# A change to a kernel

A Trainium2 kernel in raw Bass. Each change is traced through the code before it is run; then its result is given, and at the end why.

## The inputs

From the reference program:

~~~python
D_MODEL = 1024
BATCH = 1
SEQ = 256
DEPTH = 2
HEAD_DIM = 64
ROPE_THETA = 10000.0
A_Q_HEADS = 8
A_KV_HEADS = 2
A_WINDOW = 128
A_BLOCK = 128
B_Q_HEADS = 8
B_Q_RANK = 256
B_IDX_HEADS = 8
B_IDX_DIM = HEAD_DIM
B_TOPK_MAX = 256
B_QBLOCK = 128
C_HEADS = 16
C_BLOCK = 256
C_TOPK = 3
C_QCHUNK = 16
D_FF = 4 * D_MODEL
N_EVEN = (DEPTH + 1) // 2
N_ODD = DEPTH // 2
DN_ALPHA = (2 * DEPTH) ** 0.25
DN_BETA = (8 * DEPTH) ** -0.25
LN_EPS = 1e-5
RMS_EPS = 1e-6
AB_WIDTHS = (A_Q_HEADS * HEAD_DIM, A_KV_HEADS * HEAD_DIM, A_KV_HEADS * HEAD_DIM,
             B_Q_RANK, HEAD_DIM, HEAD_DIM, B_IDX_DIM, B_IDX_HEADS)
AB_IN_WIDTH = sum(AB_WIDTHS)
AB_MIX_WIDTH = (A_Q_HEADS + B_Q_HEADS) * HEAD_DIM
C_WIDTH = C_HEADS * HEAD_DIM
N_A_LAYERS = DEPTH // 2
N_B_LAYERS = DEPTH - N_A_LAYERS
HGRN_EXPAND = 128
HGRN_HEADS = D_MODEL // HGRN_EXPAND
HGRN_DK = HGRN_EXPAND
HGRN_DV = D_MODEL // HGRN_HEADS
HGRN_CHUNK = 64
MLA_HEADS = 16
MLA_NOPE = 128
MLA_ROPE = 64
MLA_V = 128
def setup_inputs(seed=0):
    out = dict(first_inputs(seed))
    for name, value in second_inputs(seed + 1).items():
        if name != "x":
            out[name + "_2"] = value
    return out
def setup_inputs(seed=0):
    import zlib
    import numpy as np
    out = dict(_drawn_inputs(seed))
    spreads = {}
    factors = {'ab_q_norm': 8.0,
     'ab_sinks': 6.295,
     'hgrn_norm_2': 3.351,
     'hgrn_g_norm_2': 4.693,
     'mla_norm_2': 8.0,
     'mla_q_norm_2': 8.0,
     'kv_in_norm_2': 8.0,
     'kv_norm_2': 8.0,
     'final_norm_2': 8.807,
     'mlp_norm_2': 4.258}
    for name, (base, spread) in spreads.items():
        noise = np.random.default_rng([zlib.crc32(name.encode()), seed]).standard_normal(out[name].shape)
        drawn = base * np.exp(spread * noise) if base else spread * noise
        out[name] = __import__('jax').numpy.asarray(drawn.astype(out[name].dtype))
    for name, factor in factors.items():
        out[name] = (out[name] * factor).astype(out[name].dtype)
    return out
~~~

## The kernel

This version passes the check below. Parts that the changes do not touch are left out, as marked.

~~~python
import math
import concourse.bass as bass
from concourse import mybir
from contextlib import ExitStack
D = 1024
SEQ = 256
P = 128
TT = SEQ // P
KT = D // P
HD = 64
D_FF = 4 * D
HEADS_A, KV_A, HEADS_B, HEADS_C = 8, 2, 8, 16
# ... lines 13 to 15 left out
MLA_HEADS, NOPE, ROPE = 16, 128, 64
# ... lines 17 to 41 left out
LEVELS = 8
# ... lines 43 to 55 left out
HTF = 0
# ... lines 57 to 62 left out
def two_block_kernel(nc, stream, ada_w, ada_b, x, x_t, pos, cols, ln_g, ln_b, sinks, g_norm, final_norm,
# ... lines 64 to 67 left out
    AX = mybir.AxisListType
    ctx = ExitStack()
    with ctx:
# ... lines 71 to 77 left out
        X = sb("X", [P, TT, D])
# ... lines 79 to 81 left out
        A = sb("A", [P, ARENA])
# ... lines 83 to 107 left out
        mx, nb, sm, sk, ri = (sb(x_, [P, 4, 2]) for x_ in ("mx", "nb", "sm", "sk", "ri"))
        banks = ctx.enter_context(nc.psum_tensor("banks", [P, 8, 512], f32))
        B = [banks[:, i, :] for i in range(8)]
# ... lines 111 to 128 left out
        start_bias = X[0:1, :, :].rearrange("p t d -> p (t d)")
# ... lines 130 to 133 left out
        gate_bufs = [((0, 2), X[:, :, :].rearrange("p t d -> p (t d)")), ((2, 5), arena(ADAW, 3 * D)),
# ... lines 135 to 202 left out
        (consts_ready, bias_col, c_exp, ang_ready, trig_done, ada_used, gate_used, acc_zero, ada_col, col_ready, gate_ps, gate_read, turn_f,
         turn_ps, roped, s_done, max_done, exp_done, t_done, pt_done, pv_done, o_done) = map(sem, (
            "consts_ready", "bias_col", "c_exp", "ang_ready", "trig_done", "ada_used", "gate_used", "acc_zero", "ada_col", "col_ready", "gate_ps",
            "gate_read", "turn_f", "turn_ps", "roped", "s_done", "max_done", "exp_done", "t_done", "pt_done", "pv_done",
            "o_done"))
        (ix_ps, ix_relu, ix_used, chosen, e_done, silu_done, lb_in, lb_exp, lv_ps, lv_used, s01_done, ho_ps, ho_sq, ho_read, sq_done, half_ready, staged, o_ready,
         out_ready, stored, duo_scores, duo_max, duo_exp, duo_diag, duo_turned, duo_probs, duo_out, duo_hi, duo_ready) = map(sem, (
            "ix_ps", "ix_relu", "ix_used", "chosen", "e_done", "silu_done", "lb_in", "lb_exp", "lv_ps", "lv_used", "s01_done",
            "ho_ps", "ho_sq", "ho_read", "sq_done", "half_ready", "staged", "o_ready", "out_ready", "stored", "duo_scores", "duo_max",
            "duo_exp", "duo_diag", "duo_turned", "duo_probs", "duo_out", "duo_hi", "duo_ready"))
        C_T = {"cq_ab": (R_lo[:, 4:6, :], R_lo[:, 6:8, :]), "cq": (hT_hi[:, 4:6, :], hT_lo[:, 4:6, :]),
               "ckv": (hT_hi[:, 6:8, :], hT_lo[:, 6:8, :])}
        def duo(g):
            buf = [A[:, HTF + 768 * (g % 2) + 384 * e:][:, 0:384] for e in range(2)]
            if g < 8:
                kv = g // 2
                v = [[A[:, AB_TOK + 256 * t + (64 * kv if g < 4 else 128):][:, 0:64] for t in range(TT)]] * 2
                diag = [A[:, AB_TMP + 512 * (g % 2) + 256 * e:][:, 0:256] for e in range(2)]
                q, k, mask, units = ((g, 4 + kv, "band", (AB + 1, AB + 2, AB + 5 + kv)) if g < 4 else
                                     (4 + g, 6, "chosen", (AB + 1, AB + 3, AB + 4)))
                return dict(q=tile_at(AB_QK, q), k=tile_at(AB_QK, k), v=v, p=buf, diag=diag, mask=mask, units=units,
                            bank=4 if g % 2 == 0 else 0, to=[t_[:, g, :] for t_ in (hT_hi, hT_lo)])
            c, j = g - 8, (g - 8) // 2
            v = [[A[:, C_V + D * t + 128 * c + 64 * e:][:, 0:64] for t in range(TT)] for e in range(2)]
            q, k = tile_at(C_QK, 4 * j + c % 2), tile_at(C_QK, 4 * j + 2 + c % 2)
            return dict(q=q, k=k, v=v, p=buf, diag=[q, k], mask="causal", units=(CU + j, CU + 4 + 2 * j, CU + 5 + 2 * j),
                        bank=0 if c >= 5 else 4, to=[t_[:, c, :] for t_ in (R_hi, R_lo)])
        def fill_bank(u, i):
            return {HG: 4, HG + 1: 5}.get(u, i % 2)
        def head(n):
            pp = A[:, HTF + 384 * (n % 2):][:, 0:384], A[:, HTF + 768 + 384 * (n % 2):][:, 0:384]
            return dict(qk=[(tile_at(L_QN, n), tile_at(L_KN, n), 0, NOPE),
                            (tile_at(L_QR, n // 2), tile_at(L_KR, 0), 64 * (n % 2), ROPE)],
                        v=[A[:, L_V + 2 * D * t + 128 * n:][:, 0:128] for t in range(TT)], o=tile_at(L_QN, n), pp=pp,
# ... lines 237 to 242 stand in the diff
                   "la": [tile_at(L_QN, j) for j in range(8)], "lb": [tile_at(L_QN, 8 + j) for j in range(8)]}
        STAGE = {"hg": (HTF, HTF + 512), "la": (TURNED, TURNED), "lb": (HTF, HTF + 512)}
        TURN_TO = {"ab": (hT_hi, hT_lo), "c": (R_hi, R_lo), "hg": (R_hi, R_lo), "la": (R_hi, R_lo),
                   "lb": (hT_hi, hT_lo)}
        ATT_SCALE, MLA_SCALE = HD ** -0.5, (NOPE + ROPE) ** -0.5
        def fills(u, form, src, reader, dsts):
            return [("fill", u, i, len(dsts), form, src, reader, d) for i, d in enumerate(dsts)]
        LAG, DUO_LAG = 3, 2
        def whole(s_, k):
            return [("ada", s_, k, part) for part in range(SUMS[s_])]
        def turn_pair(name, j):
            return [("turn", name, j)]
        def rest(u):
            return [("rest", u)]
        def downs(u0, groups, after=None, tiles=range(TT), held_low=()):
            s, n_ = [], len(groups)
            for j, g in enumerate(groups):
                if j < n_ - 2:
                    s += [("down", u0 + j, g, j == 0, tiles)] + (after or {}).get(j, [])
                    s += [] if j in held_low else rest(u0 + j + SLOTS)
            return s + [("last", u0 + n_ - 2, groups[-2:])]
        def ab_steps():
            cq = A[:, AB_CQ:AB_CQ + 512]
            s = rest(1) + rest(2) + fills(AB, "N", "h", "plain", [two(cq)]) + [("norm2", cq, AB)]
            s += fills(AB + 1, "N", "h", "plain", [two(A[:, AB_TOK:AB_TOK + 512])]) + rest(3) + [("angles",)]
            s += fills(AB + 2, "T", "h", "rope", [AB_TMP])
            s += [("turn2", cq, COL["ab_q"], "cq_ab", 0)] + rest(AB + 4)
            s += fills(AB + 3, "T", "h", "rope", [AB_TMP]) + [("trig",)]
            rope = lambda tile: [("rope", AB_TMP, TURNED, AB_QK + 256 * tile, 512)]
            s += rope(4) + [("gate_sum", 0, 5, 6, 0, 1)] + rest(AB + 5)
            f = fills(AB + 4, "T", "cq_ab", "rope", [AB_TMP] * 4)
            s += [f[0]] + rope(6) + rest(AB + 6) + [("gate_sum", 4, 2, 3), f[1]] + rope(12) + [("gate_sum", 6, 4, 7), f[2]]
            s += rope(14) + rest(AB + 7) + [f[3]] + rope(8) + [("gate0",)]
            s += fills(AB + 5, "T", "h", "rope", [AB_TMP]) + rope(10)
# ... lines 277 to 347 left out
        def mla_steps():
# ... lines 349 to 368 left out
            for n in range(MLA_HEADS + LAG):
                s += [("head", n)]
# ... lines 371 to 464 left out
        def _(pe):
# ... lines 466 to 475 left out
            def mm3(o, lh, ll, rh, rl, start, stop):
                pe.matmul(o, lh, rh, start=start, stop=False, skip_group_check=True)
                pe.matmul(o, lh, rl, start=False, stop=False, skip_group_check=True)
                return pe.matmul(o, ll, rh, start=False, stop=stop, skip_group_check=True)
# ... lines 480 to 483 left out
            def fill(u, part, parts, form, src, reader):
# ... lines 485 to 488 left out
                bank = B[b]
                if u not in led:
# ... lines 491 to 496 left out
                    if form == "W":
                        t, h = part // 2, part % 2
                        for k in range(kts):
                            last = mm3(bank[:, :], hh[:, k, P * t:P * t + P], hl[:, k, P * t:P * t + P],
                                       wh[:, k, 512 * h:512 * h + 512], wl[:, k, 512 * h:512 * h + 512], k == 0,
                                       k == kts - 1)
                    else:
                        for a in range(1 if form == "Th" else 2):
                            o = bank[:, 256 * a:256 * a + 256]
# ... lines 506 to 652 left out
            def duo_qk(g):
                d = duo(g)
                all_of(d["units"])
                before = max((i for i in range(g) if duo(i)["bank"] == d["bank"]), default=None)
                if before is not None:
                    pe.wait_ge(duo_exp, 2 * before + 2)
                if d["bank"] == 0:
# ... lines 660 to 662 left out
                for t in range(TT):
                    for e in range(2):
                        r = slice(64 * e, 64 * e + 64)
                        pe.matmul(B[d["bank"] + e][:, P * t:P * t + P * (t + 1)], d["q"][r, P * t:P * t + P],
                                  d["k"][r, 0:P * (t + 1)], start=t == 0, stop=False, skip_group_check=True)
                for e in range(2):
                    if d["mask"] == "causal":
                        o = B[d["bank"] + e].rearrange("p (a b) -> p a b", b=256)[:, :, 0:P]
                        m = causal_b[:, :].unsqueeze(1).to_broadcast([P, 2, P])
                    else:
                        o, m = B[d["bank"] + e][:, 0:384], (band_b if d["mask"] == "band" else chosen_b)[:, :]
                    last = pe.matmul(o, ident_b[:, :], m, start=False, stop=True, skip_group_check=True)
# ... lines 675 to 685 left out
            def duo_pv(g):
# ... lines 687 to 692 left out
                for t in range(TT):
                    for e in range(2):
                        m = pe.matmul(B[3][64 * e:64 * e + 64, P * t:256], d["v"][e][t],
                                      d["p"][e][:, 0:256] if t == 0 else d["p"][e][:, 256:384], start=t == 0, stop=t == 1,
                                      skip_group_check=True)
# ... lines 698 to 702 left out
            def group_x(b, t, j, by_vector=False):
                pe.wait_ge(y_read, n["y"] + (2 * t + j if n["turned"] == "hg" else 2 * j + t) + 1)
                group(b, [X[:, t, P * f:P * f + P] for f in range(4 * j, 4 * j + 4)], by_vector)
# ... lines 706 to 723 left out
                    group_x(4, 1, 0)
            def qk_pair(k):
                heads = [head(k), head(k + 1)]
                at = 4 if k % 4 == 0 else 2
                for h in heads:
                    all_of(h["units"])
                if at == 2:
                    for b in (2, 3):
                        claim(b)
                        held[b] = (exp_done, k + b - 1)
                elif k >= 4:
                    pe.wait_ge(exp_done, k - 2)
                part = lambda e, t: B[at + e][:, 0:128] if t == 0 else B[at + e][:, 128:384]
                for e in range(2):
                    for t in range(TT):
                        q, kk, _, _ = heads[e]["qk"][0]
                        pe.matmul(part(e, t), q[:, P * t:P * t + P], kk[:, 0:P * (t + 1)], start=t == 0, stop=False,
                                  skip_group_check=True)
                for t in range(TT):
                    for e in range(2):
                        q, kk, off, w = heads[e]["qk"][1]
                        pe.matmul(part(e, t), q[off:off + w, P * t:P * t + P], kk[off:off + w, 0:P * (t + 1)], start=False,
                                  stop=False, skip_group_check=True)
                for e in range(2):
                    pe.matmul(B[at + e].rearrange("p (a b) -> p a b", b=256)[:, :, 0:P], ident_b[:, :],
                              causal_b[:, :].unsqueeze(1).to_broadcast([P, 2, P]), start=False, stop=True,
                              skip_group_check=True).then_inc(s_done, 1)
            def turn_probs(k):
                pe.wait_ge(exp_done, k + 1)
                if k >= 1:
                    pe.wait_ge(pt_done, k)
                for i in range(3):
                    m = pe.transpose(B[6][:, P * i:P * i + P], head(k)["pp"][0][:, P * i:P * i + P], ident[:, :])
                m.then_inc(t_done, 1)
# ... lines 758 to 769 stand in the diff
                def up(k, kp, u, s):
                    first = isinstance(k, int) and k < 2
                    if first:
                        claim((f0 + kp) % 2)
                    else:
                        pe.wait_ge(u_sum, k + (PAIRS * m - 1))
                    pe.wait_ge(lo_done, u + 1)
                    wh = w_hi[:, s, :].rearrange("p (k n) -> p k n", k=KT)
                    wl = w_lo[:, s, :].rearrange("p (k n) -> p k n", k=KT)
                    late = isinstance(k, int) and k == 0 and m >= 2
                    order = [(a, kt) for a in range(2) for kt in range(KT)]
                    if late:
                        order = [(a, kt) for half in range(2) for a in range(2) for kt in range(4 * half, 4 * half + 4)]
                    if not first:
                        for kt in range(KT):
                            for a in range(2):
                                pe.matmul(two(B[2 * kp + a]), wh[:, kt, P * a:P * a + P], hT[:, :, kt, :], start=kt == 0,
                                          stop=False, skip_group_check=True)
                            for a in range(2):
                                last = pe.matmul(B[2 * kp + a][:, 0:256], wl[:, kt, P * a:P * a + P], hT_hi[:, kt, :],
                                                 start=False, stop=kt == KT - 1, skip_group_check=True)
                        last.then_inc(unit_done, 1)
                        return
                    for a, kt in order:
                        if isinstance(k, int) and k == 0 and a == 0 and kt % 4 == 0:
                            pe.wait_ge(pair_ready, n["pair"] - (0 if kt or m == 2 else 2 if m < 2 else 1))
                        if late and (a, kt) == (1, 0):
                            group_x(2, 1, 1, True)
                            n["y"] += 2 * TT
                        last = mm3(B[(f0 + kp) % 2][:, 256 * a:256 * a + 256],
                                   wh[:, kt, P * a:P * a + P], wl[:, kt, P * a:P * a + P],
                                   hT_hi[:, kt, :], hT_lo[:, kt, :], kt == 0 and not (late and a), kt == KT - 1)
                    last.then_inc(unit_done, 1)
                def dn(k, kp, u, s, first=False):
                    pe.wait_ge(lo_done, u + 1)
# ... lines 805 to 839 left out
            def bias_rows(b, row, n_):
                for q in range(n_):
                    m = pe.matmul(B[b][32 * q:32 * q + 32, :], ones[0:1, 0:32], row[0:1, 512 * q:512 * q + 512], start=True,
                                  stop=False, skip_group_check=True)
                return m
            def slice_rows(b, q0, k, w):
                for q in range(2):
                    at = 32 * (q0 + q)
                    m = pe.matmul(B[b][at:at + 32, :], silu_c[:, k:k + 1].to_broadcast([P, 32]), w[:, 512 * q:512 * q + 512], start=False,
                                  stop=k == KT - 1, skip_group_check=True)
                return m
            def row_columns(s_):
                pe.wait_ge(row_ready, {0: 1, 1: 3}[s_])
                for j in range(4):
                    for q in range(4):
                        r = slice(32 * q, 32 * q + 1)
                        m = pe.matmul(B[q][:, j:j + 1], mod_rows[s_][r, P * j:P * j + P], ones[r, 0:1], start=True, stop=True,
                                      skip_group_check=True)
# ... lines 858 to 860 left out
            def columns(s_):
                claim(3)
                pe.wait_ge(ada_used, adas_before(s_, KT))
                for j in range(2 * KT):
                    m = pe.matmul(B[3][:, j:j + 1], ada_acc[:, P * j:P * j + P], ones[:, 0:1], start=True, stop=True,
                                  skip_group_check=True)
# ... lines 867 to 883 left out
            for step in STEPS:
# ... lines 885 to 903 left out
                elif kind == "gate_sum":
# ... lines 905 to 907 left out
                    for i, k in enumerate(a[1:]):
                        for h in range(2):
                            m = pe.matmul(B[row_bank["gate"]][32 * h:32 * h + 32, :],
                                          silu_c[:, k:k + 1].to_broadcast([P, 32]), gate_w[k][:, 512 * h:512 * h + 512], start=False, stop=a[0] + i == KT - 1, skip_group_check=True)
# ... lines 912 to 926 left out
                elif kind == "rope":
# ... lines 928 to 934 left out
                    if w == 256:
                        pe.wait_ge(scale_ready, 1)
                        turn = pe.matmul(B[2][:, 256:512], ones[:, :], A[:, L_DIAG:L_DIAG + 256], start=True, stop=True,
                                         skip_group_check=True)
# ... lines 939 to 992 left out
                elif kind == "head":
# ... lines 994 to 996 left out
                    if k < MLA_HEADS and k % 2 == 0:
                        qk_pair(k)
                    if 0 <= k - 2 < MLA_HEADS:
                        turn_probs(k - 2)
                    if 0 <= k - 3 < MLA_HEADS:
                        pv(k - 3)
                elif kind == "turn":
                    name, j = a
                    tiles = O_TILES[name]
                    pe.wait_ge(o_done, {"la": 2 + 2 * j, "lb": 10 + 2 * j}[name])
# ... lines 1007 to 1009 left out
                elif kind in ("down", "last"):
                    u, g = a[0], a[1]
                    if kind == "down" and a[2]:
# ... lines 1013 to 1015 left out
                        if n["turned"] == "la":
                            pe.wait_ge(o_done, MLA_HEADS)
# ... lines 1018 to 1047 left out
                elif kind == "level":
                    l = a[0]
                    for g in range(2):
# ... lines 1051 to 1056 left out
                        for h in range(4 * g, 4 * g + 4):
                            for t in range(TT):
# ... lines 1059 to 1061 left out
                                bank = B[6 + g] if l == LEVELS else B[4 + 2 * g + i // 4]
                                tq = 1 if l == LEVELS else t
                                m = pe.matmul(bank[:, P * (i % 4):P * (i % 4) + P], tile_at(H_K, h)[:, P * t:P * t + P],
                                              tile_at(H_Q, h)[:, P * tq:P * tq + P], start=True, stop=True)
                        m.then_inc(lv_ps, 1)
                elif kind == "hg_out":
# ... lines 1068 to 1074 left out
                    for h in range(HG_HEADS):
                        o = B[4 + 2 * t + h // 4][:, P * (h % 4):P * (h % 4) + P]
                        if t == 1:
                            pe.matmul(o, A[:, H_S01 + P * h:H_S01 + P * h + P], v[:, 0, P * h:P * h + P], start=True,
                                      stop=False, skip_group_check=True)
                        m = pe.matmul(o, A[:, H_ST + 256 * h + P * t:H_ST + 256 * h + P * t + P],
                                      v[:, t, P * h:P * h + P], start=t == 0, stop=True, skip_group_check=True)
# ... lines 1082 to 1095 left out
        def _(act):
            n = dict(fill=0, rope=0, pair=0, rstd=0, e=0, x=0, part=0, gates=0)
            def hi(u, s, k):
# ... lines 1099 to 1101 left out
                act.activation(w_hi[:, s, :], raw[:, s, :], ACT.Copy).then_inc(hi_done, 1)
# ... lines 1103 to 1116 left out
            def normalise(t, rms):
# ... lines 1118 to 1121 left out
                act.activation(N[:, t, c], X[:, t, c], ACT.Identity, scale=rstd[:, t:t + 1], bias=bias).then_inc(n_ready, 1)
# ... lines 1123 to 1128 left out
            def duo_exps(g, e):
                d, b = duo(g), 2 * (g % 2)
                p = d["p"][e]
                if g < 4:
                    act.activation(sk[:, b:b + 2, e], nb[:, b:b + 2, e], ACT.Exp, bias=sink_r[:, 2 * g + e:2 * g + e + 1])
                for t in range(TT):
                    c = slice(P * t, P * t + P * (t + 1))
                    ins = act.activation(p[:, c], B[d["bank"] + e][:, c], ACT.Exp, bias=nb[:, b + t, e:e + 1],
                                         scale=ATT_SCALE, accum_out=sm[:, b + t, e:e + 1])
                ins.then_inc(duo_exp, 1)
            def duo_copies(g):
                for e in range(2):
                    act.wait_ge(duo_turned, 2 * g + e + 1)
                    act.activation(duo(g)["p"][e], B[6 + e][:, 0:384], ACT.Copy).then_inc(duo_probs, 1)
            def duo_high(g):
                act.wait_ge(duo_out, g + 1)
                act.activation(duo(g)["to"][0], B[3][:, 0:256], ACT.Copy).then_inc(duo_hi, 1)
# ... lines 1146 to 1161 left out
            def mlp(m, u0, s_ada, s_gate):
                f0 = n["fill"]
                def relu(k, kp, u):
# ... lines 1165 to 1170 left out
                    act.activation(two(u_f[:, kp, :]), banks[:, 2 * kp:2 * kp + 2, 256:512], ACT.Copy).then_inc(fill_read, 1)
# ... lines 1172 to 1216 left out
            def row_out(s_):
                r = slice(0, 64 if s_ == "gate" else P)
                act.activation(mod_rows[s_][r, :], B[row_bank[s_]][r, :], ACT.Copy).then_inc(row_ready, 1)
# ... lines 1220 to 1231 left out
            for step in STEPS:
# ... lines 1233 to 1252 left out
                elif kind in ("gate", "gate0"):
# ... lines 1254 to 1257 left out
                    if n["gates"] == 1:
                        act.dma_start(X[:, :, :], x.rearrange("(t p) d -> p t d", p=P)).then_inc(ld_x, 16)
# ... lines 1260 to 1278 left out
                elif kind == "fill":
# ... lines 1280 to 1285 left out
                    bank = B[fill_bank(u, n["fill"])]
# ... lines 1287 to 1289 left out
                    if reader == "value":
                        act.wait_ge(token_root, 1)
                        for t in range(TT):
                            ins = act.activation(dst[:, t, :], bank[:, 256 * t:256 * t + 256], ACT.Identity,
                                                 scale=rstd[:, 2 + t:3 + t], bias=zero8[:, 0:1])
                        ins.then_inc(fill_read, 1)
                    elif reader == "plain":
                        if len(dst.shape) == 3:
                            act.activation(dst, two(bank[:, :]), ACT.Copy).then_inc(fill_read, 1)
                        else:
                            act.activation(dst, bank[:, :], ACT.Copy).then_inc(fill_read, 1)
                    elif reader == "rope":
# ... lines 1302 to 1305 left out
                        act.activation(A[:, dst + 512 * (r % 2):][:, 0:w], bank[:, 0:w], ACT.Copy).then_inc(turn_f, 1)
                        n["rope"] += 1
                    else:
# ... lines 1309 to 1311 left out
                        if reader == "gate":
                            for t in range(TT):
                                y = bank[:, 256 * t:256 * t + 256]
# ... lines 1315 to 1337 left out
                        act.wait_ge(pair_ready, n["pair"])
                    for i in range(4):
                        ins = act.activation(A[:, L_SECOND[j] + P * i:][:, 0:P], B[4 + j][:, P * i:P * i + P], ACT.Identity,
                                             scale=SECOND[0][:, 4 * j + i:4 * j + i + 1], bias=zero8[:, 0:1])
                    ins.then_inc(second_f, 1)
                elif kind == "ada" and a[1] + 1 < KT:
                    load_ada(a[0], a[1] + 1, a[2])
                elif kind == "index":
                    h = a[0]
                    act.wait_ge(ix_ps, h + 1)
                    if h >= 2:
                        act.wait_ge(ix_used, h - 1)
                    act.activation(A[:, AB_IX + 384 * (h % 2):][:, 0:384], B[4 + h % 2][:, 0:384],
                                   ACT.Relu).then_inc(ix_relu, 1)
                elif kind == "duo":
                    g, first, last = a
                    if g < last:
                        duo_begin(g, first)
                        duo_exps(g, 0)
                    if first <= g - 2 < last:
                        duo_high(g - 2)
                    if first <= g - 1 < last:
                        duo_copies(g - 1)
                    if g < last:
                        duo_exps(g, 1)
                elif kind == "exps":
                    duo_begin(a[0], 8)
                    for e in range(2):
                        duo_exps(a[0], e)
                elif kind in ("spread", "turned"):
                    duo_copies(a[0])
                elif kind == "collect":
                    duo_high(a[0])
                elif kind == "ahead":
# ... lines 1372 to 1377 stand in the diff
                            act.wait_ge(pair_ready, n["pair"])
                        if k >= 2:
                            act.wait_ge(t_done, k - 1)
                        if k >= 4:
                            act.wait_ge(o_done, k - 3)
                        bank, pb = head_bank(k), head(k)["pp"][0]
                        act.activation(pb[:, 0:128], bank[:, 0:128], ACT.Exp, bias=nb[:, k % 4, 0:1], scale=MLA_SCALE,
# ... lines 1385 to 1395 stand in the diff
                    if j >= 2:
                        act.wait_ge(pair_ready, n["pair"] - 2)
                    elif j == 0:
                        act.wait_ge(pair_ready, n["pair"] - 1)
                        act.wait_ge(roped, n["rope"])
                    act.wait_ge(pair_turned, n["pair"] - 4)
                    at = STAGE[name][j % 2]
                    act.activation(A[:, at:at + 512], B[turn_bank(name, j)][:, :], ACT.Copy).then_inc(pair_f, 1)
                elif kind == "rows":
                    act.wait_ge(duo_out, 8 * a[0] + 8)
                    load_rows(*a)
                elif kind == "final_row":
                    act.wait_ge(pair_turned, n["pair"] - 4)
                    act.dma_start(rows[:, 0, :], final_norm.partition_broadcast(P)).then_inc(ld_fn, 16)
                elif kind == "down":
                    ahead(a[0])
                elif kind == "bound":
                    b, what, last_unit, scales, second, _ = a
                    rms = b >= 4
                    act.wait_ge(pair_ready, n["pair"])
                    def square(t):
                        if what == "lnrms":
                            act.wait_ge(x_ready, TT * n["x"] + t + 1)
                        for h in range(2):
                            if what != "lnrms":
                                act.wait_ge(y_read, 4 * b + 2 * t + h + 1)
                            c = slice(512 * h, 512 * h + 512)
                            ins = act.activation(N[:, t, c], X[:, t, c], ACT.Square, accum_out=ss[:, t, h:h + 1])
                        ins.then_inc(sq_done, 1)
                    if b == 5:
                        act.wait_ge(second_read, 1)
                        turned(2, 0, *scales)
                        turned(3, 1, *scales)
                        square(0)
# ... lines 1430 to 1489 left out
                elif kind == "token_row":
                    act.wait_ge(token_spread, 1)
                    act.activation(A[:, H_SCALE:H_SCALE + 256], B[2][:, 0:256], ACT.Copy).then_inc(token_row, 1)
# ... lines 1493 to 1501 left out
                elif kind == "level" and a[0] == LEVELS:
                    for g in range(2):
                        act.wait_ge(lv_ps, 2 * LEVELS + g + 1)
                        act.activation(A[:, H_S01 + 512 * g:H_S01 + 512 * g + 512], B[6 + g][:, :],
                                       ACT.Copy).then_inc(s01_done, 1)
# ... lines 1507 to 1516 left out
                elif kind == "turn_tile":
                    t = a[0]
                    for j in range(2):
                        n["pair"] += 1
                        act.wait_ge(pair_turned, n["pair"] - 4)
                        act.activation(hTf[:, 4 * j:4 * j + 4, P * t:P * t + P],
                                       B[2 * t + j][:, :].rearrange("p (k s) -> p k s", k=4), ACT.Copy).then_inc(pair_f, 1)
# ... lines 1524 to 1552 left out
        def _(v):
            n = dict(step=0, fill=0, plain=0, rope=0, pair=0, e=0, z=0, row=0, n=0, gates=0, x=0, y=0, sq=0, root=0, out=0, half=0, f=0, staged=0, u={})
            def link(ins):
                n["step"] += 1
                ins.then_inc(v_step, 1)
                v.wait_ge(v_step, n["step"])
# ... lines 1559 to 1582 left out
            def affine(t):
# ... lines 1584 to 1586 left out
                link(v.tensor_tensor(X[:, t, :], N[:, t, :], rows[:, 0, :], ALU.mult))
                v.tensor_tensor(X[:, t, :], X[:, t, :], rows[:, 1, :], ALU.add).then_inc(x_ready, 1)
# ... lines 1589 to 1622 left out
            def mlp(m, u0, s_ada, s_gate):
# ... lines 1624 to 1670 left out
                if m >= 2:
                    n["step"] = st + 4
                    for t in range(TT):
# ... lines 1674 to 1677 left out
                        link(v.reciprocal(nmr[:, t:t + 1], ve[:, t:t + 1]))
# ... lines 1679 to 1707 left out
            def duo_maxima(g):
                b, at = 2 * (g % 2), duo(g)["bank"]
                v.wait_ge(duo_scores, g + 1)
                for t in range(TT):
                    ins = v.reduce_max(mx[:, b + t, :], banks[:, at:at + 2, P * t:P * t + P * (t + 1)], AX.X)
                link(ins)
                if g < 4:
                    sinks_n = sink_n[:, 2 * g:2 * g + 2].unsqueeze(1).to_broadcast([P, TT, 2])
                    v.scalar_tensor_tensor(out=nb[:, b:b + 2, :], in0=mx[:, b:b + 2, :], scalar=-ATT_SCALE, in1=sinks_n,
                                           op0=ALU.mult, op1=ALU.min).then_inc(duo_max, 1)
                else:
                    v.tensor_scalar(nb[:, b:b + 2, :], mx[:, b:b + 2, :], -ATT_SCALE, None, ALU.mult).then_inc(duo_max, 1)
            def duo_diagonal(g, e):
                b = 2 * (g % 2)
                v.wait_ge(duo_exp, 2 * g + e + 1)
                if g < 4:
                    link(v.tensor_tensor(sm[:, b:b + 2, e], sm[:, b:b + 2, e], sk[:, b:b + 2, e], ALU.add))
                link(v.reciprocal(ri[:, b:b + 2, e], sm[:, b:b + 2, e]))
                for t in range(TT):
                    ins = v.tensor_scalar(duo(g)["diag"][e][:, P * t:P * t + P], ident[:, :], ri[:, b + t, e:e + 1], None,
                                          ALU.mult)
                ins.then_inc(duo_diag, 1)
            def duo_low(g):
                hi, lo = duo(g)["to"]
                v.wait_ge(duo_hi, g + 1)
                v.tensor_tensor(lo, B[3][:, 0:256], hi, ALU.subtract).then_inc(duo_ready, 1)
            def bend(reader, dst):
                i = n["e"]
                e = A[:, H_E + 512 * (i % 2):][:, 0:512]
                n["e"] += 1
                v.wait_ge(e_done, n["e"])
                if reader == "silu":
                    v.scalar_tensor_tensor(out=dst, in0=e, scalar=1.0, in1=dst, op0=ALU.add, op1=ALU.mult).then_inc(silu_done, 1)
                elif reader == "gate":
                    link(v.scalar_tensor_tensor(out=dst, in0=two(e), scalar=1.0, in1=dst, op0=ALU.add, op1=ALU.mult))
                    if i == 8:
                        v.wait_ge(ld_gn, 16)
                    g4 = dst.rearrange("p t (h v) -> p t h v", v=P)
                    gb = gn_r.unsqueeze(1).unsqueeze(1).to_broadcast([P, TT, 2, P])
                    v.tensor_tensor(g4, g4, gb, ALU.mult).then_inc(silu_done, 1)
                else:
                    f, k = A[:, H_F + 512 * dst:][:, 0:512], A[:, H_K + 512 * dst:][:, 0:512]
                    for q in range(2):
                        c, m = slice(256 * q, 256 * q + 256), 2 * dst + q
                        (link if q else mark)(v.tensor_scalar(
                            f[:, c], e[:, c], lb_c[:, 1, m:m + 1], lb_c[:, 0, m:m + 1], ALU.mult, ALU.add))
                    v.tensor_scalar(k, f, -1.0, 1.0, ALU.mult, ALU.add).then_inc(silu_done, 1)
            def zero_acc():
                v.memset(ada_acc, 0.0).then_inc(acc_zero, 1)
            v.memset(zero8[:, :], 0.0)
            v.memset(ones[:, :], 1.0).then_inc(consts_ready, 1)
            v.wait_ge(c_exp, 1)
            link(v.tensor_scalar(tmp_c[:, 0, :], silu_c[:, :], 1.0, None, ALU.add))
            link(v.reciprocal(tmp_c[:, 1, :], tmp_c[:, 0, :]))
            v.tensor_tensor(silu_c[:, :], tmp_c[:, 1, :], vec[:, 0:KT], ALU.mult).then_inc(silu_ready, 1)
            def angles():
                ang, cs = angle_tiles[0], angle_tiles[1]
                v.wait_ge(ld_pos, 32)
                link(v.tensor_copy(cs, ang.bitcast(mybir.dt.int32)))
                link(v.tensor_scalar(ang, cs, rc[:, 0:1], None, ALU.mult))
                for i, quarter in enumerate((0.0, 0.25)):
                    r = angle_tiles[2 + i]
                    link(v.tensor_scalar(cs, ang, 1.0 / TWO_PI, quarter, ALU.mult, ALU.add))
                    link(v.tensor_scalar(cs, cs, ROUNDER, None, ALU.add))
                    link(v.tensor_scalar(cs, cs, ROUNDER, None, ALU.subtract))
                    link(v.tensor_copy(r, ang))
                    for part in TWO_PI_PARTS:
                        link(v.scalar_tensor_tensor(out=r, in0=cs, scalar=-part, in1=r, op0=ALU.mult, op1=ALU.add))
                    if quarter:
                        link(v.tensor_scalar(r, r, TWO_PI / 4, None, ALU.add))
                    link(v.tensor_scalar(r, r, PI_BELOW, -PI_BELOW, ALU.min, ALU.max))
                v.wait_ge(ld_sink, 16)
                mark(v.tensor_scalar(sink_n, sink_r[:, :], -1.0, None, ALU.mult))
                r = angle_tiles[2]
                v.tensor_scalar(r, r, rc[:, 1:2], None, ALU.mult).then_inc(ang_ready, 1)
            def finish(s):
                v.wait_ge(ada_col, s + 1)
                shift, sc1 = B[3][:, 0:KT], B[3][:, KT:2 * KT]
                by_bank = lambda x_: x_.rearrange("p (b k) -> p b k", b=2) if s < 2 else x_
                if s < 2:
                    shift, sc1 = banks[:, 0:2, 0:4], banks[:, 2:4, 0:4]
                if s == 0:
                    link(v.tensor_scalar(by_bank(sc_c[:, :]), sc1, 1.0, None, ALU.add))
                    v.tensor_copy(by_bank(bi_c[:, :]), shift).then_inc(col_ready, 1)
# ... lines 1792 to 1798 left out
            for step in STEPS:
# ... lines 1800 to 1930 left out
                    if h == IDX_HEADS - 1:
                        for t in range(TT):
                            c = slice(256 * t, 256 * t + P)
                            link(v.tensor_tensor(score[:, c], score[:, c], causal_b[:, :], ALU.add))
                elif kind == "topk":
                    c = [slice(128 * t, 128 + 256 * t) for t in range(TT)]
                    for t in range(TT):
                        (link if t else mark)(v.max(m8[:, t, :], score[:, c[t]]))
                    for t in range(TT):
                        (link if t else mark)(v.match_replace(score[:, c[t]], m8[:, t, :], score[:, c[t]], TAKEN))
                elif kind == "chosen":
                    link(v.tensor_scalar(chosen_b[:, :], score, TAKEN / 2, NEG, ALU.is_gt, ALU.mult))
                    for t in range(TT):
                        c = slice(256 * t, 256 * t + P)
                        ins = v.tensor_tensor(chosen_b[:, c], chosen_b[:, c], causal_b[:, :], ALU.min)
                        if t == 0:
                            link(ins)
                    ins.then_inc(chosen, 1)
                elif kind == "duo":
                    g, first, last = a
                    if first <= g - 1 < last:
                        duo_diagonal(g - 1, 0)
                    if g < last:
                        duo_maxima(g)
                    if first <= g - 1 < last:
                        duo_diagonal(g - 1, 1)
                    if first <= g - 2 < last:
                        duo_low(g - 2)
                elif kind == "score":
                    duo_maxima(a[0])
                elif kind in ("spread", "diag"):
                    for e in range(2):
                        duo_diagonal(a[0], e)
                elif kind == "collect":
                    duo_low(a[0])
                elif kind == "head":
                    k = a[0]
                    for i in (k, k + 1) if k < MLA_HEADS and k % 2 == 0 else ():
                        v.wait_ge(s_done, i + 1)
                        bank = head_bank(i)
                        v.reduce_max(mx[:, i % 4, 0:1], bank[:, 0:128], AX.X)
                        link(v.reduce_max(mx[:, i % 4, 1:2], bank[:, 128:384], AX.X))
                        v.tensor_scalar(nb[:, i % 4, :], mx[:, i % 4, :], -MLA_SCALE, None, ALU.mult).then_inc(max_done, 1)
                    if 0 <= k - 3 < MLA_HEADS:
                        j = k - 3
# ... lines 1976 to 1983 stand in the diff
                    split(two(A[:, at:at + 512]), *(t_[:, c, :] for t_ in TURN_TO[name]))
                elif kind == "bound":
                    b, what, last_unit, _, second, lead = a
                    if b == 0:
                        v.wait_ge(ld_x, 16)
                    if b < 4:
                        v.wait_ge(gate_read, b + 1)
                    def gated(t, h):
                        if (t, h) == (1, 1):
                            v.wait_ge(unit_done, last_unit + 1)
                        else:
                            v.wait_ge(y_done, 3 * b + 2 * t + h + 1)
                        c = slice(512 * h, 512 * h + 512)
                        v.tensor_tensor(N[:, t, c], B[4 + 2 * t + h][:, :], gate_r[:, c], ALU.mult).then_inc(y_read, 1)
                        n["y"] += 1
                    def added(t, h):
                        c = slice(512 * h, 512 * h + 512)
                        v.wait_ge(y_read, n["y"])
                        link(v.scalar_tensor_tensor(out=X[:, t, c], in0=X[:, t, c], scalar=ALPHA, in1=N[:, t, c],
                                                    op0=ALU.mult, op1=ALU.add))
                        (link if h else mark)(v.bn_stats(bn[:, t, h, :], X[:, t, c]))
                    def residual(t, halves=(0, 1)):
                        for h in halves:
                            if b < 4:
                                gated(t, h)
                                added(t, h)
                                continue
                            if (t, h) == (1, 1):
                                v.wait_ge(unit_done, last_unit + 1)
                            else:
                                v.wait_ge(y_done, 3 * b + (t + 2 * h if b == 6 else 2 * t + h) + 1)
                            y, c = B[4 + 2 * t + h], slice(512 * h, 512 * h + 512)
                            if b - 1 in LATE:
                                ins = v.scalar_tensor_tensor(out=X[:, t, c], in0=y[:, :], scalar=nmr[:, t:t + 1], in1=X[:, t, c],
                                                             op0=ALU.mult, op1=ALU.add)
                            else:
                                ins = v.tensor_tensor(X[:, t, c], y[:, :], X[:, t, c], ALU.add)
# ... lines 2021 to 2023 left out
                            if t == 1 and b not in RAW:
                                (link if h else mark)(v.bn_stats(bn[:, t, h, :], X[:, t, c]))
                    def half(rms):
                        v.wait_ge(rstd_ready, n["root"])
                        ins = (v.tensor_scalar(N[:, 1, 0:512], X[:, 1, 0:512], rstd[:, 1:2], None, ALU.mult) if rms else
                               v.tensor_scalar(N[:, 1, 0:512], X[:, 1, 0:512], mv[:, 1, 0:1], rstd[:, 1:2],
# ... lines 2030 to 2032 left out
                    def stage(bank=2, last=True):
# ... lines 2034 to 2040 left out
                        else:
                            ins = v.tensor_tensor(hTf[:, c, q], B[bank][:, :].rearrange("p (k s) -> p k s", k=4),
# ... lines 2043 to 2138 left out
                    if what == "final":
# ... lines 2140 to 2148 left out
                        for h in range(2):
                            c = slice(512 * h, 512 * h + 512)
                            v.scalar_tensor_tensor(out=N[:, 1, c], in0=X[:, 1, c], scalar=rstd[:, 1:2], in1=rows[:, 0, c],
# ... lines 2152 to 2199 left out
                elif kind == "hg_start":
# ... lines 2201 to 2208 left out
                    link(v.reciprocal(tmp_c[:, 1, :], tmp_c[:, 0, :]))
# ... lines 2210 to 2252 left out
                elif kind == "hg_out":
# ... lines 2254 to 2260 left out
                    link(v.reduce_sum(ve[:, c], sq, AX.X))
# ... lines 2262 to 2271 left out
def kernel(**inputs):
# ... lines 2273 to 2295 left out
    uq = g["mla_w_uq_2"][0].reshape(RANK, MLA_HEADS, NOPE + ROPE)
# ... lines 2297 to 2357 left out
~~~

## The check

Each version is built for the chip and then run in the instruction-level simulator with its race detector on. The run must end, and the outputs must be finite and agree with the reference within bounds. A version can fail by a data race, a semaphore race, a deadlock, NaN or inf, wrong values, a read of memory that it has not written, or a refusal by the build. The simulator fills memory that was never written with NaN and refuses most reads of bytes that still belong to an earlier tile. The race detector takes semaphore waits and drains, with what follows from them, as order. Queue order serves between TensorE's matmuls and transposes, except in the row-tile case below; on another engine it does not order a compute instruction's write after an earlier compute instruction's read, whatever the distance. It also counts as data races, when nothing orders them, two engines on one PSUM bank and 32-partition quadrant, reads included; two matmuls from different row tiles of one tiling mode into one bank and quadrant; and two Pool instructions in which different Q7 cores both read or both write the same 16 partitions, the cores being counted from each operand's start partition. A wait on an engine's compute instruction covers its earlier compute instructions. Most reads of SBUF or PSUM bytes last written under another tensor's name are refused, padding included.

## Change 1, to the kernel above

~~~diff
--- before.py
+++ after.py
@@ -237,6 +237,8 @@
                         units=(ML + 1, ML + 4) + ((ML + 3, ML + 5, ML + 6) if n < 8 else (ML + 7, ML + 8, ML + 9)))
         def head_bank(k):
             return B[(4 if k % 4 < 2 else 2) + k % 2]
+        def out_half(k):
+            return B[7][:, 256 * (k % 2):256 * (k % 2) + 256]
         def turn_bank(name, j):
             return j % 2 if name == "la" else j
         O_TILES = {"hg": [tile_at(H_F, j) for j in range(8)],
@@ -758,12 +760,13 @@
             def pv(k):
                 h = head(k)
                 pe.wait_ge(pt_done, k + 1)
-                if k >= 1:
-                    pe.wait_ge(o_done, k)
+                if k >= 2:
+                    pe.wait_ge(o_done, k - 1)
                 pt = h["pp"][1]
-                pe.matmul(B[7][:, 0:P], pt[:, 0:P], h["v"][0], start=True, stop=True, skip_group_check=True)
-                pe.matmul(B[7][:, P:2 * P], pt[:, P:2 * P], h["v"][0], start=True, stop=False, skip_group_check=True)
-                pe.matmul(B[7][:, P:2 * P], pt[:, 2 * P:3 * P], h["v"][1], start=False, stop=True,
+                out = out_half(k)
+                pe.matmul(out[:, 0:P], pt[:, 0:P], h["v"][0], start=True, stop=True, skip_group_check=True)
+                pe.matmul(out[:, P:2 * P], pt[:, P:2 * P], h["v"][0], start=True, stop=False, skip_group_check=True)
+                pe.matmul(out[:, P:2 * P], pt[:, 2 * P:3 * P], h["v"][1], start=False, stop=True,
                           skip_group_check=True).then_inc(pv_done, 1)
             def mlp(m, u0, s_gate):
                 f0, p0 = n["fill"], n["plain"]
@@ -1372,6 +1375,11 @@
                     ahead(a[0])
                 elif kind == "head":
                     k = a[0]
+                    if 0 <= k - 2 < MLA_HEADS:
+                        act.wait_ge(t_done, k - 1)
+                        if k - 2 >= 2:
+                            act.wait_ge(pv_done, k - 3)
+                        act.activation(head(k - 2)["pp"][1], B[6][:, 0:384], ACT.Copy).then_inc(pt_done, 1)
                     if k < MLA_HEADS:
                         act.wait_ge(max_done, k + 1)
                         if k == 0:
@@ -1385,11 +1393,6 @@
                                        accum_out=sm[:, k % 4, 0:1])
                         act.activation(pb[:, 128:384], bank[:, 128:384], ACT.Exp, bias=nb[:, k % 4, 1:2],
                                        scale=MLA_SCALE, accum_out=sm[:, k % 4, 1:2]).then_inc(exp_done, 1)
-                    if 0 <= k - 2 < MLA_HEADS:
-                        act.wait_ge(t_done, k - 1)
-                        if k - 2 >= 2:
-                            act.wait_ge(pv_done, k - 3)
-                        act.activation(head(k - 2)["pp"][1], B[6][:, 0:384], ACT.Copy).then_inc(pt_done, 1)
                 elif kind == "turn":
                     name, j = a
                     n["pair"] += 1
@@ -1976,8 +1979,9 @@
                         o, q = head(j)["o"], j % 4
                         v.wait_ge(pv_done, j + 1)
                         link(v.reciprocal(ri[:, q, :], sm[:, q, :]))
-                        v.tensor_scalar(o[:, 0:P], B[7][:, 0:P], ri[:, q, 0:1], None, ALU.mult)
-                        v.tensor_scalar(o[:, P:2 * P], B[7][:, P:2 * P], ri[:, q, 1:2], None, ALU.mult).then_inc(o_done, 1)
+                        out = out_half(j)
+                        v.tensor_scalar(o[:, 0:P], out[:, 0:P], ri[:, q, 0:1], None, ALU.mult)
+                        v.tensor_scalar(o[:, P:2 * P], out[:, P:2 * P], ri[:, q, 1:2], None, ALU.mult).then_inc(o_done, 1)
                 elif kind == "turn":
                     name, j = a
                     at, c = STAGE[name][j % 2], slice(2 * j, 2 * j + 2)
~~~

### Trace

1. The diff, hunk by hunk.
 - `out_half(k)`: new view of `B[7]`, columns 0:256 for even heads and 256:512 for odd heads, 128 partitions, fp32.
 - `pv(k)` on TensorE: the wait goes from `o_done >= k` (k >= 1) to `o_done >= k - 1` (k >= 2). The three matmuls write `out_half(k)`.
 - ScalarE "head" step: the copy of `B[6]` into `head(k-2)["pp"][1]`, with its waits on `t_done` and `pv_done`, moves ahead of the exps of head k.
 - The old place of that copy is removed.
 - VectorE "head" step: the scaling of head j reads `out_half(j)` instead of `B[7][:, 0:256]`.

2. Shape and legality of `out_half`. `B[7]` is `banks[:, 7, :]`, 512 fp32, exactly one 2 KiB bank. Even heads use bytes 0 to 1023, odd heads bytes 1024 to 2047. Each matmul writes 128 columns, within one bank. VectorE reads one PSUM tensor input and writes an SBUF tile, which is legal. Bounds hold for k = 0 to 15.

3. Do the accumulation bits survive the sharing? The Trainium skill's PSUM page says a `start` matmul clears the bits of the whole bank on the quadrants written, leaving data. Inside `pv(k)` the order is start on columns 0:128, start on 128:256, then `start=False` on 128:256. The last start precedes the only accumulating matmul, and matmuls complete in program order. No other head's group is open in between, because one call issues all three. The finished half of head k-1 loses bits but keeps its data, so the sums stay right.

4. Are the bytes read the ones written? `pv(1)` writes columns 256:512 and VectorE with j = 1 reads 256:512 after `v.wait_ge(pv_done, j + 1)`, that is 2. For j = 14 it reads 0:256 after `pv_done >= 15`. Writer and reader agree for every parity.

5. Overwriting of a half. `pv(2)` writes 0:256, last read for head 0; it waits `o_done >= 1`, which head 0's second `tensor_scalar` raises. `pv(15)` waits `o_done >= 14`, so head 13 has been read. A wait on that instruction covers the first `tensor_scalar` as well. By address the double buffering is sound.

6. By bank it needs another check, since both halves lie in bank 7 on all four quadrants. Question: is `pv(k)` ordered after VectorE's read of head k-1? Its waits are `pt_done >= k + 1` and `o_done >= k - 1`. Head k-1 is read only when `o_done` becomes k, so the direct wait no longer covers it. An indirect chain must be sought.

7. First trip, k = 1. `pv(1)` waits `pt_done >= 2` and has no `o_done` wait. The read of head 0 needs `pv_done >= 1` and raises `o_done` to 1. `pt_done` = 2 comes from the ScalarE copy for head 1, at ScalarE step 3, whose waits are `t_done >= 2` and, as k - 2 = 1, no `pv_done`. Before it on ScalarE, steps 0 to 2 do exps of heads 0, 1, 2; their `o_done` waits start only at k >= 4. Those exps need `max_done` up to 3, raised by VectorE at step 2 (heads 2 and 3), before VectorE step 3, where head 0 is scaled. Nothing there contains `o_done >= 1`.

8. TensorE's own earlier waits for k = 1. `pv(1)` is issued in step 4, after `qk_pair(4)`, which waits `exp_done >= 2`, and `turn_probs(2)`, which waits `exp_done >= 3` and `pt_done >= 2`. `exp_done` = 3 is head 2, needing `max_done >= 3`: VectorE step 2. Again this lies before VectorE step 3. Lines 994 to 996 of the TensorE branch are left out; no printed line supplies the order.

9. Middle trip, k = 8. `pv(8)` waits `o_done >= 7` (heads 0 to 6) and `pt_done >= 9`. The copy for head 8 is at ScalarE step 10; it waits `t_done >= 9` and `pv_done >= 7`. Now it precedes exp 10; the last exp before it is head 9, with `o_done >= 6`. `turn_probs(9)` at TensorE step 11 waits `exp_done >= 10`, the exp of head 9 again, whose `max_done >= 10` comes from VectorE step 8, which precedes the scaling of head 5. The read of head 7 is at VectorE step 10. No chain reaches `o_done` = 8. Even the old position of the copy would only have brought in exp 10's `o_done >= 7`.

10. Last trip, k = 15. `pv(15)` waits `o_done >= 14` and `pt_done >= 16`. The copy for head 15 is at ScalarE step 17, after the exp of head 15, whose waits are `o_done >= 12` and `max_done >= 16`. The read of head 14 raises `o_done` to 15, for which nothing waits here. The pair is unordered too.

11. Consequence of steps 6 to 10. The three matmuls of `pv(k)` write bank 7, quadrants 0 to 3, while VectorE may be reading head k-1 from bank 7, the same quadrants. The PSUM page states that TensorE write with VectorE read on one bank and quadrant collides even on disjoint columns, and that a guard must go by bank and quadrant. The check counts that as a data race. The reverse direction, read of k-1 after `pv(k-1)`, is ordered by `pv_done`, but that does not hold back `pv(k)`.

12. Does the moved copy deadlock? At ScalarE step k it waits `t_done >= k - 1`, given by `turn_probs(k-2)` at TensorE step k. That needs `exp_done >= k - 1` (head k-2) and `pt_done >= k - 2` (head k-3), both from earlier ScalarE steps. `qk_pair(k)` ahead of it needs at most `exp_done >= k - 2` by its printed wait. `pv_done >= k - 3` is head k-4, TensorE step k-1. At step 4: `t_done >= 3`, `pv_done >= 1`, both reachable. The exps then wait `max_done` and `o_done >= k - 3`, from VectorE step k-1 or, for the maxima, step k. No cycle shows.

13. Buffers under the move. The exp of head k rewrites `pp[0]` of head k-2 and still waits `t_done >= k - 1`. The copy rewrites `pp[1]` of head k-4 after `pv_done >= k - 3`. `sm[:, k % 4]` is protected by `o_done >= k - 3`. `turn_probs` rewrites `B[6]` after `pt_done >= k`, which follows the copy. No wait was lost with the removed block; all moved along.

14. Weighing: addresses, values and progress hold, but the loosened `o_done` wait leaves a TensorE write and a VectorE read of bank 7 unordered at every head from 1 to 15. The forecast is a data race reported as a PSUM bank conflict, first possible between `pv(1)` and the scaling of head 0.

Verdict before the run: it fails with a data race (chance of passing: 4 in 100).

### Result

The version failed with a data race.

~~~text
PsumBankConflict: PSUM bank conflict (core 0): PE WRITE(banks) and the earlier DVE READ(banks) both use PSUM bank 7, partitions 0-31, and nothing orders them: the earlier instruction is DVE instruction #1110 and engine PE is only synchronized with DVE instructions through #1103.
Prior Instruction I-9877 : DVE TensorScalarPtr out=[dt.float32@A_set+2176:[[16640, 128], [1, 128]]] in=[dt.float32@banks_set+3712:[[4096, 128], [1, 128]], dt.float32@ri_set+1:[[8, 128], [1, 1]]] op0=AluOpType.mult reverse0=False op1=AluOpType.bypass reverse1=False apply_transpose=False is_tensor_scalar_addr=False is_scalar_tensor_tensor=False is_tensor_tensor_scan=False negate_second_output=False  update:S[o_done]++1
Current Instruction I-5270 :  PE Matmult wait:S[pt_done]>=2 out=[dt.float32@banks_set+3840:[[4096, 128], [1, 128]]] in=[dt.float32@A_set+12672:[[16640, 128], [1, 128]], dt.float32@A_set+1152:[[16640, 128], [1, 128]]] start_tensor_calc=True stop_tensor_calc=True tile_size=(128, 128) tile_position=(0, 0) 
~~~

## Why change 1 failed

Another version passed the same check. Against the failing version (the hunks that bear on the fault; 2 others are left out):

~~~diff
--- before.py
+++ after.py
@@ -237,8 +237,6 @@
                         units=(ML + 1, ML + 4) + ((ML + 3, ML + 5, ML + 6) if n < 8 else (ML + 7, ML + 8, ML + 9)))
         def head_bank(k):
             return B[(4 if k % 4 < 2 else 2) + k % 2]
-        def out_half(k):
-            return B[7][:, 256 * (k % 2):256 * (k % 2) + 256]
         def turn_bank(name, j):
             return j % 2 if name == "la" else j
         O_TILES = {"hg": [tile_at(H_F, j) for j in range(8)],
@@ -760,13 +758,12 @@
             def pv(k):
                 h = head(k)
                 pe.wait_ge(pt_done, k + 1)
-                if k >= 2:
-                    pe.wait_ge(o_done, k - 1)
+                if k >= 1:
+                    pe.wait_ge(o_done, k)
                 pt = h["pp"][1]
-                out = out_half(k)
-                pe.matmul(out[:, 0:P], pt[:, 0:P], h["v"][0], start=True, stop=True, skip_group_check=True)
-                pe.matmul(out[:, P:2 * P], pt[:, P:2 * P], h["v"][0], start=True, stop=False, skip_group_check=True)
-                pe.matmul(out[:, P:2 * P], pt[:, 2 * P:3 * P], h["v"][1], start=False, stop=True,
+                pe.matmul(B[7][:, 0:P], pt[:, 0:P], h["v"][0], start=True, stop=True, skip_group_check=True)
+                pe.matmul(B[7][:, P:2 * P], pt[:, P:2 * P], h["v"][0], start=True, stop=False, skip_group_check=True)
+                pe.matmul(B[7][:, P:2 * P], pt[:, 2 * P:3 * P], h["v"][1], start=False, stop=True,
                           skip_group_check=True).then_inc(pv_done, 1)
             def mlp(m, u0, s_gate):
                 f0, p0 = n["fill"], n["plain"]
~~~

The message names the pair. `banks` offset 3840 is 7·512 + 256, so the write, carrying `pt_done`>=2, is the first matmul of `pv(1)` into `out_half(1)`. Offset 3712 is 7·512 + 128, the VectorE scaling of head 0 that raises `o_done` to 1.

The change lets `pv(k)` wait only `pe.wait_ge(o_done, k - 1)` from `k >= 2`, so `pv(1)` has no `o_done` wait. Its `pt_done` wait leads through the ScalarE copy for head 1 and the exps of heads 0 to 2, which need VectorE maxima issued before head 0's scaling. The message confirms that PE is synchronized with DVE only through #1103, while the read is #1110.

Deciding rule: one PSUM bank and quadrant, two engines, whatever the columns. It is in the stated check, the message and the Trainium skill's PSUM page. The halves are disjoint in columns but share bank 7 in every quadrant.

Restoring `if k >= 1:` with `pe.wait_ge(o_done, k)` removes the overlap and cures it; dropping `out_half` then only returns to one set of columns. That wait was also the protection in the original kernel. A chip would be harmed too if the accesses overlap in time: the page reports `PSUM_COLLISION` and wrong data for colliding readers (not run).

The trace in hindsight. The forecast was right. Steps 6 to 8 decided it: the bank question, then `pv(1)` traced to `max_done >= 3`, ahead of head 0's scaling; the message names that very pair. Recounted: `pt_done >= 2`, `exp_done >= 3`, and for the middle trip `o_done >= 7` against a needed 8, all agree.

Steps 9, 10 and 14 go further than the print allows: "at every head from 1 to 15" rests on left-out step lists, where the "turn" branch's `o_done` waits might fall between heads. Step 8's left-out TensorE lines are settled for `pv(1)` only. In this run step 12's "No cycle shows" is not tested past `pv(1)`, because the report names that matmul. No second fault was named.

To carry over. When a PSUM buffer is split into halves and its reuse wait is loosened by one trip, check whether both halves lie in one bank and quadrant; if so, the writer must still be ordered after the other engine's read of the other half.
